# A change to a kernel

A Trainium2 kernel in Tile. Each change is traced through the code before it is run; then its result is given, and at the end why.

## The inputs

From the reference program:

~~~python
D_MODEL = 1024
BATCH = 1
SEQ = 1024
DEPTH = 1
GRID_W = 64
CTX_LEN = 256
D_HYENA = D_MODEL // 2
SHORT_CONV = 3
FILTER_BANDS = 16
FILTER_EMB = 1 + 2 * FILTER_BANDS
FILTER_ORDER = 64
DECAY_TARGET = 1e-2
FAST_DECAY_PCT = 0.3
SLOW_DECAY_PCT = 1.5
HEAD_DIM = 64
D_ATTN = D_MODEL // 2
N_HEADS = D_ATTN // HEAD_DIM
N_KV_HEADS = N_HEADS // 4
GQA_GROUP = N_HEADS // N_KV_HEADS
D_KV = N_KV_HEADS * HEAD_DIM
WINDOW = 128
BLOCK = 128
NB_SIDE = WINDOW // BLOCK
KEYS_PER_BLOCK = (2 * NB_SIDE + 1) * BLOCK
ROPE_BASE = 10000.0
NEG_INF = -1e30
N_BRANCHES = 2
IN_SPLITS = (3 * D_HYENA, 3 * D_HYENA + D_ATTN, 3 * D_HYENA + D_ATTN + D_KV, 3 * D_HYENA + D_ATTN + 2 * D_KV)
IN_COLS = IN_SPLITS[-1] + N_BRANCHES * D_MODEL
N_GROUPS = 4
EXPERTS_PER_GROUP = 4
N_EXPERTS = N_GROUPS * EXPERTS_PER_GROUP
TOP_K = 2
D_EXPERT = D_MODEL // 4
LN_EPS = 1e-5
DEEPNORM_ALPHA = (2.0 * DEPTH) ** 0.25
DEEPNORM_BETA = (8.0 * DEPTH) ** -0.25
~~~

The reference program's inputs, by name, type and shape:

~~~text
x: float32 [1, 1024, 1024]
c: float32 [1, 1024]
ctx: float32 [1, 256, 1024]
c_ctx: float32 [1024]
ada_w: float32 [1, 1024, 6144]
ada_b: float32 [1, 6144]
w_in: float32 [1, 1024, 4352]
hy_conv_w: float32 [1, 3, 1, 1536]
hy_conv_b: float32 [1, 1536]
hy_w1: float32 [1, 33, 64]
hy_b1: float32 [1, 64]
hy_w2: float32 [1, 64, 64]
hy_b2: float32 [1, 64]
hy_w3: float32 [1, 64, 64]
hy_b3: float32 [1, 64]
hy_w4: float32 [1, 64, 1024]
hy_freq: float32 [1, 64]
hy_bias: float32 [1, 512]
attn_sinks: float32 [1, 8]
w_branch_hy: float32 [1, 512, 1024]
w_branch_attn: float32 [1, 512, 1024]
w_out: float32 [1, 1024, 1024]
ln1_g: float32 [1, 1024]
ln1_b: float32 [1, 1024]
w_group: float32 [1, 1024, 4]
b_group: float32 [1, 4]
w_router: float32 [1, 1024, 16]
b_router: float32 [1, 16]
w_gate_e: float32 [1, 16, 1024, 256]
w_up_e: float32 [1, 16, 1024, 256]
w_down_e: float32 [1, 16, 256, 1024]
ln2_g: float32 [1, 1024]
ln2_b: float32 [1, 1024]
~~~

## The kernel

This version passes the check below. Parts that the changes do not touch are left out, as marked.

~~~python
import math
import numpy as np
from contextlib import ExitStack
import concourse.bass as bass
import concourse.tile as tile
from concourse import mybir
F32 = mybir.dt.float32
F32R = mybir.dt.float32r
BF16 = mybir.dt.bfloat16
I32 = mybir.dt.int32
AF = mybir.ActivationFunctionType
OP = mybir.AluOpType
AX = mybir.AxisListType.X
PSUM = bass.MemoryType.PSUM
DRAM = bass.MemoryType.DRAM
P = 128
# ... lines 17 to 19 left out
KD = 8
CTX = 256
DH = 512
NE = 16
DE = 256
# ... lines 25 to 30 stand in the diff
NEG = -1e30
PI = math.pi
# ... lines 33 to 49 left out
    C, S = np.cos(np.outer(t, th)), np.sin(np.outer(t, th))
# ... lines 51 to 62 left out
def _constants():
    f32 = np.float32
    c = {}
    fw = np.zeros((7, 128, 2, 3, 128), f32)
# ... lines 67 to 77 left out
    c["k_fw"], c["k_iv"] = fw.reshape(7, 128, 768), iv.reshape(7, 128, 1024)
    pf = np.zeros((128, 2, 2, 4, 128), f32)
    pi = np.zeros((128, 2, 2, 256), f32)
    for i, phi in enumerate((0, PI)):
        V, Vs, Ha, Hb, G = _packed(phi)
        for s, m in enumerate((V, Vs, Ha, Hb)):
            pf[:, i, 0, s], pf[:, i, 1, s] = _hl(m)
        G = G / 16
        pi[:, i, 0], pi[:, i, 1] = _hl(np.concatenate([G, G if i == 0 else -G], 1))
    c["k_pf"], c["k_pi"] = pf.reshape(128, 2048), pi.reshape(128, 1024)
    tt = np.linspace(0.0, 1.0, L).astype(f32)
    w = (f32(2.0 * PI) * np.arange(L, dtype=f32) / f32(L)).astype(f32)
    bands = np.linspace(1e-4, 15.0, 16).astype(f32)
    bw = (bands[None] * w[:, None]).astype(f32).astype(np.float64)
    z = np.concatenate([tt[:, None], np.cos(bw), -np.sin(bw)], 1).astype(f32)
# ... lines 93 to 99 stand in the diff
    ang = ang.astype(f32).astype(np.float64)
    pair = (np.arange(128) % 64) // 2
    sgn = np.where(np.arange(128) % 2 == 0, -1.0, 1.0)
    c["k_rope"] = np.stack([np.cos(ang).T[pair], np.sin(ang).T[pair] * sgn[:, None]], 1).astype(f32).reshape(128, 2048)
    q, kk = np.arange(128)[:, None], np.arange(128)[None]
    prev, nxt = np.where(kk >= q, 0.0, NEG), np.where(kk <= q, 0.0, NEG)
    z128 = np.zeros((128, 128))
    masks = np.concatenate([z128, z128, prev, z128, nxt, z128, z128, prev, z128, z128, z128, z128, z128, z128, nxt], 1)
    c["k_mask"] = masks.astype(f32)
    small = np.zeros((128, 128 + 128 + 16 + 4 + 16 + 16 + 3), f32)
# ... lines 110 to 120 left out
def _arrays(inp):
# ... lines 122 to 125 left out
    a["ada_w"] = g["ada_w"][0]
    col = lambda v: v.reshape(-1, 128).T
# ... lines 128 to 130 left out
    a["cols"] = np.concatenate(
        [np.stack([col(g["c"][0]), col(g["c_ctx"])], 2).reshape(128, 16), col(ab[:2048]),
         col(cw[0]), col(cw[1]), col(cw[2]), col(g["hy_conv_b"][0]), col(g["hy_bias"][0]),
         dup(g["hy_b1"][0]), dup(g["hy_b2"][0]), dup(g["hy_b3"][0]), dup(g["hy_freq"][0])], 1)
    a["rows"] = np.stack([g["ln1_g"][0], g["ln1_b"][0], g["ln2_g"][0], g["ln2_b"][0]])
# ... lines 136 to 148 stand in the diff
    a["w_out"] = g["w_out"][0]
    wr = np.concatenate([g["w_group"][0], g["w_router"][0]], 1)
    a["w_rt"] = wr.reshape(8, 128, 20).transpose(1, 0, 2).reshape(128, 160)
    e4 = lambda w: w.reshape(NE, 8, 128, DE).transpose(0, 2, 1, 3)
    gu = np.stack([e4(g["w_gate_e"][0]), e4(g["w_up_e"][0])], 3)
    a["w_gu"] = gu.reshape(NE * 128, 8 * 512)
    a["w_dn"] = g["w_down_e"][0].reshape(NE, 2, 128, D).transpose(0, 2, 1, 3).reshape(NE * 128, 2 * D)
    return {k: np.ascontiguousarray(v) for k, v in a.items()}
def weave(*streams):
    st = [[g, float(n), 0] for g, n in streams]
    while st:
        st.sort(key=lambda s: s[2] / s[1])
        s = st[0]
        try:
            next(s[0])
            s[2] += 1
        except StopIteration:
            st.remove(s)
def run(g):
    for _ in g:
        pass
class K:
    def __init__(self, tc, A, out, dbg=None):
        self.tc, self.nc, self.A, self.out = tc, tc.nc, A, out
# ... lines 173 to 178 left out
        mm(ps, whi, xhi, start=first, stop=False)
        mm(ps, whi, xlo, start=False, stop=False)
        mm(ps, wlo, xhi, start=False, stop=last)
# ... lines 182 to 192 left out
    def build(self):
        tc, nc, A = self.tc, self.nc, self.A
        with ExitStack() as es:
            cst = es.enter_context(tc.tile_pool(name="cst", bufs=1, reuse_waits="tile"))
            self.dram = es.enter_context(tc.tile_pool(name="dram", bufs=1, space=DRAM, reuse_waits="tile"))
            self.sml = es.enter_context(tc.tile_pool(name="sml", bufs=4, reuse_waits="tile"))
# ... lines 199 to 203 left out
            cols = cst.tile([P, 16 + 16 + 48 + 4 + 4], F32, name="cols")
            nc.sync.dma_start(cols, A["cols"])
            self.cols = cols
# ... lines 207 to 215 left out
            self.onec = cst.tile([P, 1], F32, name="onec")
            nc.vector.memset(self.onec, 1.0)
            self.nrm = cst.tile([P, 4], F32, name="nrm")
            dt = lambda s, n: self.dram.tile(s, F32, name=n)
            self.d_gate = [dt([P, 1024], f"d_gate{i}") for i in range(16)]
# ... lines 221 to 227 stand in the diff
            self.d_ids = dt([NE * ROWS_E, 1], "d_ids")
            self.d_ov = self.dram.tile([NOV, 2], I32, name="d_ov")
            self.d_hy = [dt([P, 1024], f"d_hy{i}") for i in range(4)]
            self.d_row = dt([4, 1024], "d_row")
            with tc.tile_pool(name="hT", bufs=1, side="right", reuse_waits="tile") as hp:
                self.hT = [[hp.tile([P, 1024], F32R, name=f"hT{s}{k}") for k in range(KD)] for s in range(2)]
                cps = ExitStack()
                cp = cps.enter_context(tc.tile_pool(name="cT", bufs=1, side="right", reuse_waits="tile"))
                self.cT = [[cp.tile([P, 2, 256], F32R, name=f"cT{s}{k}") for k in range(4)] for s in range(2)]
# ... lines 237 to 245 stand in the diff
            self.phase_moe()
    def phase_start(self):
        tc, nc, A = self.tc, self.nc, self.A
        with ExitStack() as es:
# ... lines 250 to 255 stand in the diff
                nc.sync.dma_start(x, A["x"][t * P:(t + 1) * P])
                mu, rs = self.stats(sb, x, f"x{t}")
                n = sb.tile([P, 1024], F32, name=f"xn{t}", tag="xn", bufs=8)
                nc.vector.tensor_scalar(n, x, mu, rs, op0=OP.subtract, op1=OP.mult)
                xn.append(n)
            s2 = sb.tile([P, 8, 2], F32, name="s2", bufs=1)
            nc.scalar.activation(s2, cols[:, :16].rearrange("p (k c) -> p k c", c=2), AF.Silu)
            self.silc = self.sml.tile([P, 8], F32, name="silc", bufs=1)
            nc.vector.tensor_copy(self.silc, s2[:, :, 0])
            pm = ps.tile([P, 16, 2], F32, name="pm", bufs=1)
            for k in range(KD):
                w = sb.tile([P, 2048], F32, name=f"aw{k}", tag="aw", bufs=3)
                nc.sync.dma_start(w, A["ada_w"][k * P:(k + 1) * P, :2048])
                for j in range(16):
                    nc.tensor.matmul(pm[:, j], w[:, j * P:(j + 1) * P], s2[:, k], start=(k == 0 and j == 0),
                                     stop=(k == KD - 1), skip_group_check=True)
            ad = self.sml.tile([P, 16, 2], F32, name="ad", bufs=1)
            nc.vector.tensor_add(ad, pm, cols[:, 16:32].unsqueeze(2).to_broadcast([P, 16, 2]))
            nc.vector.tensor_scalar(ad[:, 8:], ad[:, 8:], 1.0, None, op0=OP.add)
            for g in range(2):
                for k in range(KD):
                    pt = ps.tile([P, 512], F32, name="pt")
                    for i in range(4):
# ... lines 279 to 285 stand in the diff
                nc.sync.dma_start(x, A["ctx"][t * P:(t + 1) * P])
                mu, rs = self.stats(sb, x, f"c{t}")
                n = sb.tile([P, 1024], F32, name=f"cn{t}", tag="xn", bufs=8)
                nc.vector.tensor_scalar(n, x, mu, rs, op0=OP.subtract, op1=OP.mult)
                cn.append(n)
            for k in range(4):
                pt = ps.tile([P, 512], F32, name="pt")
                for kk in range(2):
                    for i in range(2):
                        o = kk * 256 + i * P
                        nc.tensor.transpose(pt[:, o:o + P], cn[i][:, (2 * k + kk) * P:(2 * k + kk + 1) * P], self.ident)
                for kk in range(2):
                    self.mod_split(sb, pt[:, kk * 256:(kk + 1) * 256], ad, 2 * k + kk, 1,
                                   self.cT[0][k][:, kk], self.cT[1][k][:, kk])
    def mod_split(self, sb, pt, ad, k, c, hi, lo):
        nc = self.nc
        t = sb.tile([P, 512], F32, name="hm", tag="hm", bufs=3)
        t = t[:, :pt.shape[-1]]
# ... lines 304 to 319 stand in the diff
            for h in range(2):
                pt = ps.tile([P, 512], F32, name="pf", tag="pf")
                nc.tensor.matmul(pt, hw[:kk, l * P:(l + 1) * P], cur[:, h * 512:(h + 1) * 512], start=True, stop=True)
                nc.scalar.activation(arg[:, h * 512:(h + 1) * 512], pt, AF.Identity, bias=fb[:, l:l + 1], scale=fr)
            t = sb.tile([P, 1024], F32, name=f"tn{l}", tag="tn", bufs=1)
            nc.vector.tensor_scalar(t, arg, 1.0 / (2 * PI), MAGIC, op0=OP.mult, op1=OP.add)
            nc.vector.tensor_scalar(t, t, MAGIC, None, op0=OP.subtract)
            nc.vector.scalar_tensor_tensor(arg, t, -TWO_PI_HI, arg, op0=OP.mult, op1=OP.add)
            nc.vector.scalar_tensor_tensor(arg, t, -TWO_PI_LO, arg, op0=OP.mult, op1=OP.add)
            nc.vector.tensor_scalar(arg, arg, 3.1415925, -3.1415925, op0=OP.min, op1=OP.max)
# ... lines 330 to 369 stand in the diff
        self.split(hi, lo, raw)
        return hi, lo
    def proj(self, pp, w, cb, ctx=None):
        whi, wlo = w
        for g in range(2):
            ps = pp.tile([P, 512], F32, name="pj", tag="pj")
            for k in range(KD):
                self.mm3(ps, whi[:, k], wlo[:, k], self.hT[0][k][:, g * 512:(g + 1) * 512],
                         self.hT[1][k][:, g * 512:(g + 1) * 512], k == 0, k == KD - 1)
            cb(g, ps)
            yield
        if ctx is not None:
            ps = pp.tile([P, 512], F32, name="pjc", tag="pj")
            for k in range(KD):
                self.mm3(ps[:, :256], whi[:, k], wlo[:, k], self.cT[0][k // 2][:, k % 2], self.cT[1][k // 2][:, k % 2],
                         k == 0, k == KD - 1)
            ctx(ps[:, :256])
            yield
    def att_tiles(self, at):
# ... lines 389 to 395 stand in the diff
            sb = es.enter_context(tc.tile_pool(name="qk_sb", bufs=1, reuse_waits="tile"))
            pp = es.enter_context(tc.tile_pool(name="qk_ps", bufs=3, space=PSUM, reuse_waits="tile"))
# ... lines 398 to 407 left out
            run(self.proj(pp, self.load_w(A["w_in"][16], "k"),
                          lambda g, ps: nc.scalar.activation(kb[:, g * 512:(g + 1) * 512], ps, AF.Copy),
                          lambda ps: nc.scalar.activation(kb[:, 1024:], ps, AF.Copy)))
            rotate(kb)
            for v in range(2):
                for o in range(2):
                    src = kb[v * 64:(v + 1) * 64]
                    own, hi, lo = slice(v * 64, v * 64 + 64), self.kk[0][v], self.kk[1][v]
                    dst = own if o == 0 else slice(64 - v * 64, 128 - v * 64)
                    nc.scalar.activation(hi[dst], src, AF.Copy)
                    nc.vector.tensor_sub(lo[dst], src, hi[own].bitcast(F32))
            vb = sb.tile([P, 1280], F32, name="vb", tag="kvb")
            run(self.proj(pp, self.load_w(A["w_in"][17], "v"),
                          lambda g, ps: nc.scalar.activation(vb[:, g * 512:(g + 1) * 512], ps, AF.Copy),
                          lambda ps: nc.scalar.activation(vb[:, 1024:], ps, AF.Copy)))
            for t0 in range(0, 10, 4):
                n = min(4, 10 - t0)
                pt = pp.tile([P, 4, 2, 64], F32, name="vtp", tag="pt", bufs=2)
                for i in range(n):
                    nc.tensor.transpose(pt[:, i].rearrange("p v c -> p (v c)"), vb[:, (t0 + i) * P:(t0 + i + 1) * P],
                                        self.ident)
# ... lines 429 to 435 stand in the diff
                rotate(qb)
                for v in range(2):
                    own, oth = slice(v * 64, v * 64 + 64), slice(64 - v * 64, 128 - v * 64)
                    q = self.qs[2 * c + v]
# ... lines 440 to 511 stand in the diff
            W = min(n + 2, 8) * P - k0
            kv = c // 2
            sp = pp.tile([P, 1536], F32, name="sp", tag="sp", bufs=1)
            for a in range(2):
                win = sp[:, 512 - W:512] if a == 0 else sp[:, 1024:1024 + W]
                ctx = sp[:, 512:768] if a == 0 else sp[:, 768:1024]
                q = self.qs[2 * c + a][:, n * P:(n + 1) * P]
# ... lines 519 to 526 stand in the diff
                src = sp[:, 512 - W:768] if a == 0 else sp[:, 768:1024 + W]
                if a == 0:
# ... lines 529 to 531 left out
                nc.vector.tensor_tensor_reduce(p[:, a, :T], src, mk[:, o:o + T], 1.0, self.sink[:, h0 + a:h0 + a + 1],
                                               OP.add, OP.max, m[:, a:a + 1])
            nc.vector.tensor_scalar(m[:, 2:4], m[:, 0:2], -1.0, None, op0=OP.mult)
            nc.vector.tensor_sub(m[:, 4:6], self.sink[:, h0:h0 + 2], m[:, 0:2])
            for a in range(2):
                nc.scalar.activation(p[:, a, :T], p[:, a, :T], AF.Exp, bias=m[:, 2 + a:3 + a], accum_out=m[:, 6 + a:7 + a])
            nc.scalar.activation(m[:, 4:6], m[:, 4:6], AF.Exp)
            nc.vector.tensor_add(m[:, 6:8], m[:, 6:8], m[:, 4:6])
            nc.vector.reciprocal(m[:, 6:8], m[:, 6:8])
            for a in range(2):
                nc.gpsimd.tensor_scalar(p[:, a, :T], p[:, a, :T], m[:, 6 + a:7 + a], None, op0=OP.mult)
            st[i] = (p, k0, W)
        def values(i):
# ... lines 545 to 549 left out
            po = pp.tile([P, 256], F32, name="po", tag="po", bufs=1)
            first = True
            for j0 in range(0, len(ch), 2):
                g = ch[j0:j0 + 2]
                pt = pp.tile([P, 512], F32, name="pt", tag="pt", bufs=2)
                for i2, cc in enumerate(g):
                    for a in range(2):
                        o = i2 * 256 + a * P
                        nc.tensor.transpose(pt[:, o:o + P], p[:, a, cc[a]:cc[a] + P], self.ident)
# ... lines 559 to 561 left out
                nc.scalar.activation(th[:, :N], pt[:, :N], AF.Copy)
                nc.vector.tensor_sub(tl[:, :N], pt[:, :N], th[:, :N].bitcast(F32))
                for i2, cc in enumerate(g):
                    for x in (th, tl):
# ... lines 566 to 580 stand in the diff
            yield
            if i > 0:
                values(i - 1)
            yield
# ... lines 585 to 601 stand in the diff
        stt = nc.vector.scalar_tensor_tensor
        def pair(z, n):
            h, l = R2(n + "h"), R2(n + "l")
            self.split(h, l, z)
            return h, l
        def tree_c(T):
            AB, ab, cn = T8("AB"), T4("ab"), T2("cn")
            add(AB[:, :4], T[:, :4], T[:, 4:])
            sub(AB[:, 4:], T[:, :4], T[:, 4:])
            add(ab[:, :2], AB[:, 0:2], AB[:, 2:4])
            sub(ab[:, 2:], AB[:, 0:2], AB[:, 2:4])
            add(cn[:, 0], ab[:, 0], ab[:, 1])
            sub(cn[:, 1], ab[:, 0], ab[:, 1])
            m = T2("m")
# ... lines 616 to 650 left out
        def load_g(i):
            G = sb.tile([P, 2, 2, 256], F32R, name=f"G{i}", tag="G", bufs=2)
# ... lines 653 to 666 left out
        def inv(i, Y):
            G = load_g(i)
            h, l = Y
            ps = pp.tile([P, 2, 256], F32, name="inv", tag="iv", bufs=2)
            for c in range(2):
                cs = slice(c * P, (c + 1) * P)
# ... lines 673 to 675 left out
        def combine(pl, mi, w):
            nd, m, e = T4("nd"), T2("cm"), T2("ce")
            mf, ef = m.rearrange("p a b -> p (a b)"), e.rearrange("p a b -> p (a b)")
            copy(m, mi, AF.Copy)
            n2 = nd.rearrange("p (h c) x -> p h c x", h=2)
            add(n2[:, 0], pl, m)
            sub(m, pl, m)
            mv, ev = (x.rearrange("p c (r t) -> p c r t", r=2) for x in (m, e))
            copy(ev[:, :, 0], mv[:, :, 1], AF.Copy, scale=math.sin(w))
# ... lines 685 to 691 stand in the diff
            V = T8("V")
            for t in range(0, 8, 2):
                ps = bank("vt")
                for i in range(2):
                    for c in range(2):
                        o = (t + i) * P
                        nc.tensor.transpose(ps[:, i, c * P:(c + 1) * P],
# ... lines 699 to 706 stand in the diff
            nB = []
            for i in range(2):
                Y = leaf(4 + i, lv[i], lh[i])
                yield
                nB.append(inv(4 + i, Y))
                yield
# ... lines 713 to 719 stand in the diff
            hh, hl = pair(lh[3], "zh")
            vh, vl = pair(lv[3], "zv")
            Yd = T2("Yd")
            for i in range(2):
                ps = bank("pk")
                for s in range(2):
                    self.mm3(ps[:, s], PF[:, i, 0, 2 + s], PF[:, i, 1, 2 + s], hh[:, i], hl[:, i], True, True)
                H = T2("H")
                copy(H, ps, AF.Copy)
                ps = bank("pk")
                for s in range(2):
                    self.mm3(ps[:, s], PF[:, i, 0, s], PF[:, i, 1, s], vh[:, i], vl[:, i], True, True)
                t = T2("t1")
                mul(t, ps, H)
# ... lines 734 to 738 left out
            for c in range(2):
                cs = slice(c * P, (c + 1) * P)
                for i in range(2):
                    self.mm3(c256[:, c], Yh[:, i, cs], Yl[:, i, cs], PG[:, i, 0], PG[:, i, 1], i == 0, i == 1)
            m, c512 = T2("cm"), T4("c512")
            copy(m, n256, AF.Copy)
            add(c512[:, 0:2], c256, m)
            sub(c512[:, 2:4], c256, m)
            yield
            cy = T8("cy")
            nBv = nB.rearrange("p (h c) (r t) -> p h c r t", h=2, r=2)
            for J, op in ((0, add), (1, sub)):
                for j in range(2):
# ... lines 752 to 759 stand in the diff
            N = []
            for s in range(2):
                zh, zv = tree_n2(Hn, s), tree_n2(V, s)
                pm = []
                for i in range(2):
                    Y = leaf(2 * s + i, zv[i], zh[i])
                    yield
                    pm.append(inv(2 * s + i, Y))
                    yield
                N.append(combine(pm[0], pm[1], PI / 8 if s == 0 else 5 * PI / 8))
            d, ff = T4("d"), T4("ff")
            sub(d, N[0], N[1])
            add(N[0], N[0], N[1])
            dv = d.rearrange("p (h c) (r t) -> p h c r t", h=2, r=2)
            fv = ff.rearrange("p (R c) (h t) -> p R c h t", R=2, h=2)
# ... lines 775 to 781 stand in the diff
                add(o, cy[:, 4 * R:4 * R + 2].rearrange("p c (h t) -> p c h t", h=2), pr(lo[:, :, :, R]))
                stt(y[:, :, R * 512 + 256:R * 512 + 512], ff[:, 2 * R:2 * R + 2], S, cy[:, 4 * R + 2:4 * R + 4],
                    op0=OP.mult, op1=OP.add)
            yield
            for c in range(2):
                g = 2 * f + c
                v, x0 = T4("v2"), T4("x0")
                v, x0 = (a.rearrange("p a b -> p (a b)") for a in (v, x0))
                nc.sync.dma_start(v, self.d_v[g])
                nc.sync.dma_start(x0, self.d_x0[g])
# ... lines 792 to 798 stand in the diff
        with tc.tile_pool(name="mg", bufs=1, side="right", reuse_waits="tile") as mp:
            mg = [[mp.tile([P, 1024], F32R, name=f"mg{s}{k}") for k in range(8)] for s in range(2)]
            with ExitStack() as es:
                self.wpools(es)
                sb = es.enter_context(tc.tile_pool(name="m_sb", bufs=2, reuse_waits="tile"))
                pp = es.enter_context(tc.tile_pool(name="m_ps", bufs=2, space=PSUM, reuse_waits="tile"))
                yb = [[sb.tile([P, 1024], F32R, name=f"yb{s}{k}", bufs=1) for k in range(8)] for s in range(2)]
                for k in (4, 5, 6, 7, 0, 1, 2, 3):
                    r = sb.tile([P, 1024], F32, name="yr", tag="yr")
                    nc.sync.dma_start(r, self.d_hy[k] if k < 4 else self.d_at[k - 4])
                    self.split(yb[0][k], yb[1][k], r)
                for j in range(8):
                    w = self.load_w(A["w_br"][j], f"b{j}")
# ... lines 812 to 817 left out
                    for h in range(2):
                        hs = slice(h * 512, (h + 1) * 512)
# ... lines 820 to 835 left out
    def phase_out(self, mg):
        tc, nc, A = self.tc, self.nc, self.A
# ... lines 838 to 842 left out
        with ExitStack() as es:
            wo_p = es.enter_context(tc.tile_pool(name="wo", bufs=1, reuse_waits="tile"))
            sb = es.enter_context(tc.tile_pool(name="o_sb", bufs=2, reuse_waits="tile"))
            pp = es.enter_context(tc.tile_pool(name="o_ps", bufs=2, space=PSUM, reuse_waits="tile"))
# ... lines 847 to 856 left out
            wr = wo_p.tile([P, 8, 20], F32, name="wr")
# ... lines 858 to 863 left out
            for t in range(NT):
# ... lines 865 to 867 left out
                for h in range(2):
                    hs = slice(h * 512, (h + 1) * 512)
                    ps = pp.tile([P, 512], F32, name="po", tag="po", bufs=3)
# ... lines 871 to 876 left out
                x1 = sb.tile([P, 1024], F32, name="x1", tag="x1")
# ... lines 878 to 886 left out
                for q in range(2):
                    pt = pp.tile([P, 4, P], F32, name="pt", tag="pt", bufs=2)
# ... lines 889 to 902 left out
    def route(self, pp, lg, t0, t1):
        nc, sml = self.nc, self.sml
        G = t1 - t0
# ... lines 906 to 927 left out
        pr, ig = new([G, 4, 4]), new([G, 4])
# ... lines 929 to 968 left out
    def plan_rest(self, sb, pp):
# ... lines 970 to 974 left out
        fb = sb.tile([P, 1], BF16, name="ovf", bufs=1)
# ... lines 976 to 983 left out
        at = sb.tile([P, 1], I32, name="ova", bufs=1)
# ... lines 985 to 1003 left out
    def rest(self, g2):
        tc, nc, A = self.tc, self.nc, self.A
        ds = bass.ds
        n = nc.values_load(self.nov[0:1, 0:1], min_val=0, max_val=16)
        with ExitStack() as es:
            sb = es.enter_context(tc.tile_pool(name="v_sb", bufs=1))
            pp = es.enter_context(tc.tile_pool(name="v_ps", bufs=1, space=PSUM))
            with tc.For_i(0, n) as i:
# ... lines 1012 to 1023 left out
                pt = pp.tile([P, 8, P], F32, name="vpt")
# ... lines 1025 to 1039 left out
                for h in range(2):
                    hs = slice(h * 512, (h + 1) * 512)
# ... lines 1042 to 1047 left out
    def phase_moe(self):
        tc, nc, A = self.tc, self.nc, self.A
        es0 = ExitStack()
        g2 = self.brow(es0.enter_context(tc.tile_pool(name="g2", bufs=1)), self.d_row[3], "g2")
        with ExitStack() as es:
            sb = es.enter_context(tc.tile_pool(name="e_sb", bufs=2, reuse_waits="tile"))
            pp = es.enter_context(tc.tile_pool(name="e_ps", bufs=2, space=PSUM, reuse_waits="tile"))
# ... lines 1055 to 1063 left out
            for e in range(NE):
                raw = []
# ... lines 1066 to 1078 left out
    def expert(self, pp, sb, toki, idi, w, g2):
# ... lines 1080 to 1089 left out
        for k in range(4):
            pt = pp.tile([P, 2, 256], F32, name="pt", tag="pt", bufs=2)
# ... lines 1092 to 1108 left out
        hh = sb.tile([P, 2, 256], F32R, name="hh", tag="hh")
        hl = sb.tile([P, 2, 256], F32R, name="hl", tag="hl")
        self.split(hh, hl, sg)
        for s in range(2):
            y = sb.tile([P, 1024], F32, name="y", tag="y", bufs=3)
            for h in range(2):
                hs = slice(h * 512, (h + 1) * 512)
                ps = pp.tile([P, 512], F32, name="py", tag="py", bufs=2)
# ... lines 1117 to 1122 left out
    def final(self):
        tc, nc, A = self.tc, self.nc, self.A
        stt = nc.vector.scalar_tensor_tensor
        with ExitStack() as es:
            sb = es.enter_context(tc.tile_pool(name="f_sb", bufs=2, reuse_waits="tile"))
            lg_ = self.brow(sb, A["rows"][2], "l2g")
            lb_ = self.brow(sb, A["rows"][3], "l2b")
            for t in range(NT):
                x1 = sb.tile([P, 1024], F32, name="x1", bufs=8)
# ... lines 1132 to 1150 left out
    A = {n: nc.dram_tensor(n, a.shape, mybir.dt.from_np(a.dtype), kind="ExternalInput").ap() for n, a in arrays.items()}
# ... lines 1152 to 1156 left out
~~~

## The check

Each version is built for the chip and then run in the instruction-level simulator with its race detector on. The run must end, and the outputs must be finite and agree with the reference within bounds. A version can fail by a data race, a semaphore race, a deadlock, NaN or inf, wrong values, a read of memory that it has not written, or a refusal by the build. The simulator fills memory that was never written with NaN and refuses most reads of bytes that still belong to an earlier tile. Tile gives a tile its slot at its first write; tiles of one tag take their slots in the order in which the code first writes them, while other ready work may be reordered; a deadlock over slots is found when the kernel is built.

## Change 1, to the kernel above

~~~diff
--- before.py
+++ after.py
@@ -25,6 +25,7 @@
 CAP = 256
 ROWS_E = 1024
 PAD_ID = 2048
+NG_A = 6
 NOV = 96
 LN_EPS = 1e-5
 ALPHA = 2.0 ** 0.25
@@ -93,7 +94,8 @@
     c["k_z"] = np.concatenate([z.T, z[::-1].T], 0).astype(f32)
     deltas = np.abs(np.linspace(math.log(1e-2) / 1.5, math.log(1e-2) / 0.3, DH).astype(f32))
     dec = np.exp(-(tt[:, None] * deltas[None]).astype(f32).astype(np.float64)).astype(f32)
-    c["k_dec"] = np.stack([dec, dec[::-1]], 0).reshape(2, 8, 128, DH).transpose(1, 2, 0, 3).reshape(8, 128, 2 * DH)
+    dec = np.stack([dec, dec[::-1]], 0).reshape(2, 8, 128, 2, 256)
+    c["k_dec"] = dec.transpose(1, 3, 2, 0, 4).reshape(8, 2, 128, 512)
     pos = np.arange(L)
     inv = (f32(10000.0) ** (-np.arange(0, 32, 2, dtype=f32) / f32(32))).astype(f32)
     ang = np.concatenate([(pos // 64).astype(f32)[:, None] * inv, (pos % 64).astype(f32)[:, None] * inv], 1)
@@ -136,13 +138,14 @@
     a["srow"] = np.concatenate([g["b_group"][0], g["b_router"][0], g["attn_sinks"][0]])[None]
     a["ada_b2"] = ab[2048:].reshape(4, 1, 1024)
     a["w_in"] = g["w_in"][0].reshape(8, 128, 34, 128).transpose(2, 1, 0, 3).reshape(34, 128, 1024)
-    hw = np.zeros((128, 128 * 3 + 512), g["hy_w1"].dtype)
+    hw = np.zeros((128, 128 * 3 + 1024), g["hy_w1"].dtype)
     w1 = g["hy_w1"][0]
     hw[:33, :64], hw[33:66, 64:128] = w1, w1
     for i, n in enumerate(("hy_w2", "hy_w3")):
         o = 128 * (i + 1)
         hw[:64, o:o + 64], hw[64:, o + 64:o + 128] = g[n][0], g[n][0]
-    hw[:64, 384:], hw[64:, 384:] = g["hy_w4"][0][:, :512], g["hy_w4"][0][:, 512:]
+    w4 = hw[:, 384:].reshape(128, 2, 2, 256)
+    w4[:64, :, 0], w4[64:, :, 1] = (g["hy_w4"][0][:, s * 512:(s + 1) * 512].reshape(64, 2, 256) for s in range(2))
     a["hyw"] = hw
     wb = np.concatenate([g["w_branch_hy"][0], g["w_branch_attn"][0]], 0)
     a["w_br"] = wb.reshape(8, 128, 8, 128).transpose(2, 1, 0, 3).reshape(8, 128, 1024)
@@ -221,7 +224,7 @@
             self.d_v = [dt([P, 1024], f"d_v{i}") for i in range(4)]
             self.d_x0 = [dt([P, 1024], f"d_x0{i}") for i in range(4)]
             self.d_at = [dt([P, 1024], f"d_at{i}") for i in range(4)]
-            self.d_h = [[dt([P, 8 * 256], f"d_h{i}{j}") for j in range(2)] for i in range(2)]
+            self.d_hd = dt([P, 1024], "d_hd")
             self.d_x1 = [dt([P, 1024], f"d_x1{i}") for i in range(8)]
             self.d_h2 = dt([L, D], "d_h2")
             self.d_y = dt([2 * L, D], "d_y")
@@ -237,9 +240,7 @@
                 self.phase_start()
                 with tc.tile_pool(name="att", bufs=1, reuse_waits="tile") as at:
                     self.att_tiles(at)
-                    self.phase_qkv()
-                    cps.close()
-                    self.phase_u()
+                    self.phase_qkv(cps)
                     self.phase_att()
                 self.phase_hyena()
             self.phase_merge()
@@ -250,6 +251,7 @@
             sb = es.enter_context(tc.tile_pool(name="st_sb", bufs=2, reuse_waits="tile"))
             ps = es.enter_context(tc.tile_pool(name="st_ps", bufs=2, space=PSUM, reuse_waits="tile"))
             cols = self.cols
+            self.filter_mlp(sb, ps)
             xn = []
             for t in range(NT):
                 x = sb.tile([P, 1024], F32, name=f"x{t}", tag="x", bufs=3)
@@ -279,7 +281,6 @@
                         nc.tensor.transpose(pt[:, i * P:(i + 1) * P], xn[4 * g + i][:, k * P:(k + 1) * P], self.ident)
                     self.mod_split(sb, pt, ad, k, 0, self.hT[0][k][:, g * 512:(g + 1) * 512],
                                    self.hT[1][k][:, g * 512:(g + 1) * 512])
-            self.filter_time(sb, ps)
             cn = []
             for t in range(2):
                 x = sb.tile([P, 1024], F32, name=f"cx{t}", tag="x", bufs=3)
@@ -304,16 +305,15 @@
         nc.scalar.activation(t, pt, AF.Identity, bias=ad[:, k, c:c + 1], scale=ad[:, 8 + k, c:c + 1])
         nc.vector.tensor_copy(hi, t)
         nc.vector.tensor_sub(lo, t, hi.bitcast(F32))
-    def filter_time(self, sb, ps):
+    def filter_mlp(self, sb, ps):
         nc, A, cols = self.nc, self.A, self.cols
         z = sb.tile([66, 1024], F32, name="z", bufs=1)
-        nc.sync.dma_start(z, A["k_z"])
-        hw = sb.tile([P, 896], F32, name="hw", bufs=1)
-        nc.sync.dma_start(hw, A["hyw"])
-        o = 16 + 16 + 36 + 12 + 4
-        fr = cols[:, o + 3:o + 4]
+        nc.scalar.dma_start(z, A["k_z"])
+        hw = sb.tile([P, 384], F32, name="hw", bufs=1)
+        nc.scalar.dma_start(hw, A["hyw"][:, :384])
+        fr = cols[:, 87:88]
         fb = sb.tile([P, 3], F32, name="fb", bufs=1)
-        nc.vector.tensor_scalar(fb, cols[:, o:o + 3], fr, None, op0=OP.mult)
+        nc.vector.tensor_scalar(fb, cols[:, 84:87], fr, None, op0=OP.mult)
         cur, kk = z, 66
         for l in range(3):
             arg = sb.tile([P, 1024], F32, name=f"arg{l}", tag="arg", bufs=1)
@@ -330,40 +330,13 @@
             cur = sb.tile([P, 1024], F32, name=f"hd{l}", tag="hd", bufs=1)
             nc.scalar.activation(cur, arg, AF.Sin)
             kk = P
-        acc = sb.tile([P, 512], F32, name="acc", bufs=1)
-        for j in range(8):
-            dec = sb.tile([P, 2, 512], F32, name="dec", bufs=2)
-            nc.sync.dma_start(dec, A["k_dec"][j].rearrange("p (s c) -> p s c", s=2))
-            f = sb.tile([P, 2, 512], F32, name="fw", bufs=2)
-            sq = sb.tile([P, 2, 512], F32, name="sq", bufs=1)
-            for s in range(2):
-                pt = ps.tile([P, 512], F32, name="pf", tag="pf")
-                nc.tensor.matmul(pt, cur[s * 64:(s + 1) * 64, j * P:(j + 1) * P], hw[s * 64:(s + 1) * 64, 384:],
-                                 start=True, stop=True)
-                nc.vector.tensor_mul(f[:, s], pt, dec[:, s])
-                nc.scalar.activation(sq[:, s], f[:, s], AF.Square)
-            hh = sb.tile([P, 2, 512], F32, name="hh", bufs=1)
-            nc.vector.tensor_add(hh[:, 0], f[:, 0], f[:, 1])
-            nc.vector.tensor_sub(hh[:, 1], f[:, 0], f[:, 1])
-            for i in range(2):
-                for c in range(2):
-                    nc.gpsimd.dma_start(self.d_h[i][c][:, j * 256:(j + 1) * 256], hh[:, i, c * 256:(c + 1) * 256])
-            if j == 0:
-                nc.gpsimd.tensor_tensor(acc, sq[:, 0], sq[:, 1], op=OP.add)
-            else:
-                nc.gpsimd.tensor_tensor(acc, acc, sq[:, 0], op=OP.add)
-                nc.gpsimd.tensor_tensor(acc, acc, sq[:, 1], op=OP.add)
-        pn = ps.tile([P, 4], F32, name="pn", bufs=1)
-        for c in range(4):
-            nc.tensor.matmul(pn[:, c:c + 1], acc[:, c * P:(c + 1) * P], self.onec, start=True, stop=True)
-        nc.vector.tensor_scalar(self.nrm, pn, 1e-6, None, op0=OP.add)
-        nc.scalar.activation(self.nrm, self.nrm, AF.Sqrt)
-        nc.vector.reciprocal(self.nrm, self.nrm)
-    def wpools(self, es):
+        nc.sync.dma_start(self.d_hd, cur)
+    def wpools(self, es, wr_bufs=2):
+        self.wr_bufs = wr_bufs
         self.wp = es.enter_context(self.tc.tile_pool(name="wp", bufs=2, reuse_waits="tile"))
     def load_w(self, src, nm):
         nc = self.nc
-        raw = self.wp.tile([P, 8, P], F32, name="wr" + nm, tag="wr")
+        raw = self.wp.tile([P, 8, P], F32, name="wr" + nm, tag="wr", bufs=self.wr_bufs)
         nc.sync.dma_start(raw, src.rearrange("p (k c) -> p k c", k=8))
         hi = self.wp.tile([P, 8, P], F32R, name="wh" + nm, tag="wh")
         lo = self.wp.tile([P, 8, P], F32R, name="wl" + nm, tag="wl")
@@ -389,7 +362,7 @@
         self.kk = [[at.tile([P, 1280], F32R, name=f"kk{s}{v}") for v in range(2)] for s in range(2)]
         self.vst = at.tile([P, 10, 2, P], F32R, name="vst")
         self.qs = [at.tile([P, 1024], F32R, name=f"qs{h}") for h in range(8)]
-    def phase_qkv(self):
+    def phase_qkv(self, cps):
         tc, nc, A = self.tc, self.nc, self.A
         with ExitStack() as es:
             self.wpools(es)
@@ -429,7 +402,10 @@
                 hi, lo = self.vst[:, t0:t0 + n, :, :64], self.vst[:, t0:t0 + n, :, 64:]
                 nc.scalar.activation(hi, pt[:, :n], AF.Copy)
                 nc.vector.tensor_sub(lo, pt[:, :n], hi.bitcast(F32))
+            cps.close()
+            ap = es.enter_context(tc.tile_pool(name="ad2", bufs=1, side="right", reuse_waits="tile"))
             for c in range(4):
+                self.mod_row(ap, pp, c)
                 qb = sb.tile([P, 1024], F32, name=f"qb{c}", tag="qb", bufs=2)
                 run(self.proj(pp, self.load_w(A["w_in"][12 + c], f"q{c}"),
                               lambda g, ps: nc.scalar.activation(qb[:, g * 512:(g + 1) * 512], ps, AF.Copy)))
@@ -440,72 +416,68 @@
                     nc.scalar.activation(q[own], qb[own], AF.Copy, scale=0.125)
                     nc.vector.scalar_tensor_tensor(q[oth], qb[own], 0.125, q[own].bitcast(F32), op0=OP.mult,
                                                    op1=OP.subtract)
-    def phase_u(self):
-        tc, nc, A, cols = self.tc, self.nc, self.A, self.cols
-        with ExitStack() as es:
-            self.wpools(es)
-            sb = es.enter_context(tc.tile_pool(name="u_sb", bufs=2, reuse_waits="tile"))
-            pp = es.enter_context(tc.tile_pool(name="u_ps", bufs=3, space=PSUM, reuse_waits="tile"))
-            def conv(j, tag, bufs):
-                u = sb.tile([P, 1026], F32, name=f"u{j}", tag="u", bufs=2)
-                o = sb.tile([P, 1024], F32, name=f"o{j}", tag=tag, bufs=bufs)
-                nc.gpsimd.memset(u[:, 0:1], 0.0)
-                nc.gpsimd.memset(u[:, 1025:1026], 0.0)
-                w = [cols[:, 32 + 12 * i + j:33 + 12 * i + j] for i in range(4)]
-                def cb(g, ps):
-                    nc.scalar.activation(u[:, 1 + g * 512:1 + (g + 1) * 512], ps, AF.Copy)
-                    nc.scalar.activation(o[:, g * 512:(g + 1) * 512], ps, AF.Identity, bias=w[3], scale=w[1])
-                run(self.proj(pp, self.load_w(A["w_in"][j], f"u{j}"), cb))
-                nc.vector.scalar_tensor_tensor(o, u[:, 0:1024], w[0], o, op0=OP.mult, op1=OP.add)
-                nc.vector.scalar_tensor_tensor(o, u[:, 2:1026], w[2], o, op0=OP.mult, op1=OP.add)
-                return o
-            for c in range(4):
-                x1 = conv(4 + c, "x1", 1)
-                v = conv(8 + c, "vv", 2)
-                nc.vector.tensor_mul(v, v, x1)
-                nc.gpsimd.dma_start(self.d_v[c], v)
-                x0 = conv(c, "vv", 2)
-                nc.gpsimd.dma_start(self.d_x0[c], x0)
-            pr = es.enter_context(tc.tile_pool(name="ad_ps", bufs=2, space=PSUM, reuse_waits="tile"))
-            for i in range(4):
-                acc = sb.tile([P, 1024], F32, name=f"ac{i}", tag="ac", bufs=1)
-                nc.gpsimd.memset(acc, 0.0)
-                nc.sync.dma_start(acc[0:1], A["ada_b2"][i])
-                for k in range(KD):
-                    w = sb.tile([P, 1024], F32, name="aw2", tag="aw2", bufs=3)
-                    nc.sync.dma_start(w, A["ada_w"][k * P:(k + 1) * P, 2048 + i * 1024:3072 + i * 1024])
-                    nc.vector.scalar_tensor_tensor(acc, w, self.silc[:, k:k + 1], acc, op0=OP.mult, op1=OP.add)
-                row = sb.tile([1, 1024], F32, name=f"row{i}", tag="row", bufs=1)
-                for h in range(2):
-                    p1 = pr.tile([1, 512], F32, name="p1")
-                    nc.tensor.matmul(p1, self.onec, acc[:, h * 512:(h + 1) * 512], start=True, stop=True)
-                    nc.scalar.activation(row[:, h * 512:(h + 1) * 512], p1, AF.Identity, bias=1.0 if i == 2 else 0.0)
-                nc.gpsimd.dma_start(self.d_row[i:i + 1], row)
+    def mod_row(self, sb, pp, i):
+        nc, A = self.nc, self.A
+        acc = sb.tile([P, 1024], F32, name=f"ac{i}", tag="ac")
+        nc.gpsimd.memset(acc, 0.0)
+        nc.sync.dma_start(acc[0:1], A["ada_b2"][i])
+        for k in range(KD):
+            w = sb.tile([P, 1024], F32, name="aw2", tag="aw2", bufs=2)
+            nc.sync.dma_start(w, A["ada_w"][k * P:(k + 1) * P, 2048 + i * 1024:3072 + i * 1024])
+            nc.vector.scalar_tensor_tensor(acc, w, self.silc[:, k:k + 1], acc, op0=OP.mult, op1=OP.add)
+        for h in range(2):
+            hs = slice(h * 512, (h + 1) * 512)
+            row = sb.tile([1, 512], F32, name=f"row{i}", tag="row")
+            p1 = pp.tile([1, 512], F32, name="p1", tag="p1", bufs=1)
+            nc.tensor.matmul(p1, self.onec, acc[:, hs], start=True, stop=True)
+            nc.scalar.activation(row, p1, AF.Identity, bias=1.0 if i == 2 else 0.0)
+            nc.sync.dma_start(self.d_row[i:i + 1, hs], row)
+    def conv_all(self, pp, sb):
+        nc, A, cols = self.nc, self.A, self.cols
+        def conv(j):
+            u = sb.tile([P, 1026], F32, name=f"u{j}", tag="u", bufs=1)
+            o = sb.tile([P, 1024], F32, name=f"o{j}", tag="o", bufs=3)
+            nc.gpsimd.memset(u[:, 0:1], 0.0)
+            nc.gpsimd.memset(u[:, 1025:1026], 0.0)
+            w = [cols[:, 32 + 12 * i + j:33 + 12 * i + j] for i in range(4)]
+            def cb(g, ps):
+                nc.scalar.activation(u[:, 1 + g * 512:1 + (g + 1) * 512], ps, AF.Copy)
+                nc.scalar.activation(o[:, g * 512:(g + 1) * 512], ps, AF.Identity, bias=w[3], scale=w[1])
+            yield from self.proj(pp, self.load_w(A["w_in"][j], f"u{j}"), cb)
+            nc.vector.scalar_tensor_tensor(o, u[:, 0:1024], w[0], o, op0=OP.mult, op1=OP.add)
+            nc.vector.scalar_tensor_tensor(o, u[:, 2:1026], w[2], o, op0=OP.mult, op1=OP.add)
+            return o
+        for c in range(4):
+            x1 = yield from conv(4 + c)
+            v = yield from conv(8 + c)
+            nc.vector.tensor_mul(v, v, x1)
+            nc.sync.dma_start(self.d_v[c], v)
+            x0 = yield from conv(c)
+            nc.sync.dma_start(self.d_x0[c], x0)
     def gates(self, pp, sb, js):
         nc = self.nc
         for j in js:
             def cb(g, ps, j=j):
                 o = sb.tile([P, 512], F32, name="go", tag="go", bufs=2)
                 nc.scalar.activation(o, ps, AF.Copy)
-                nc.gpsimd.dma_start(self.d_gate[j][:, g * 512:(g + 1) * 512], o)
+                nc.sync.dma_start(self.d_gate[j][:, g * 512:(g + 1) * 512], o)
             w = self.load_w(self.A["w_in"][18 + j], f"g{j}")
             yield from self.proj(pp, w, cb)
     def phase_att(self):
         tc, nc, A = self.tc, self.nc, self.A
         with ExitStack() as es:
-            self.wpools(es)
+            self.wpools(es, 1)
             sb = es.enter_context(tc.tile_pool(name="at_sb", bufs=2, reuse_waits="tile"))
             pp = es.enter_context(tc.tile_pool(name="at_ps", bufs=2, space=PSUM, reuse_waits="tile"))
             mk = sb.tile([P, 1920], BF16, name="mk", bufs=1)
-            for i in range(2):
-                mf = sb.tile([P, 960], F32, name="mf", tag="mf", bufs=1)
-                nc.sync.dma_start(mf, A["k_mask"][:, i * 960:(i + 1) * 960])
-                nc.vector.tensor_copy(mk[:, i * 960:(i + 1) * 960], mf)
-            weave((self.attend(pp, sb, mk), 65), (self.gates(pp, sb, range(8)), 16))
+            nc.gpsimd.dma_start(mk, A["k_mask"])
+            def fill():
+                yield from self.conv_all(pp, sb)
+                yield from self.gates(pp, sb, range(NG_A))
+            weave((self.attend(pp, sb, mk), 66), (fill(), 24 + 2 * NG_A))
     def attend(self, pp, sb, mk):
         nc = self.nc
         st = {}
-        y = {}
         def scores(i):
             c, n = divmod(i, 8)
             k0 = max(n - 1, 0) * P
@@ -519,8 +491,8 @@
                 for dst, src in ((win, slice(k0, k0 + W)), (ctx, slice(1024, 1280))):
                     for s in range(2):
                         nc.tensor.matmul(dst, q, self.kk[s][kv][:, src], start=(s == 0), stop=(s == 1))
-            p = sb.tile([P, 2, 640], F32, name="p", tag="p", bufs=2)
-            m = sb.tile([P, 8], F32, name="m", tag="m", bufs=2)
+            p = sb.tile([P, 2, 640], F32, name="p", tag="p", bufs=3)
+            m = sb.tile([P, 8], F32, name="m", tag="m", bufs=4)
             T = W + 256
             h0 = 2 * c
             for a in range(2):
@@ -566,15 +538,12 @@
                         last = j0 + i2 == len(ch) - 1 and x is tl
                         nc.tensor.matmul(po, self.vst[:, cc[2], kv], x[:, i2 * 256:(i2 + 1) * 256], start=first, stop=last)
                         first = False
-            if n == 0:
-                y[c] = sb.tile([P, 1024], F32, name=f"y{c}", tag="y", bufs=2)
+            y = sb.tile([P, P], F32, name="y", tag="y", bufs=2)
             t = sb.tile([64, 256], F32, name="yt", tag="yt", bufs=2)
             nc.scalar.activation(t, po[64:128], AF.Copy)
             for a in range(2):
-                nc.vector.tensor_add(y[c][a * 64:(a + 1) * 64, n * P:(n + 1) * P], po[:64, a * P:(a + 1) * P],
-                                     t[:, a * P:(a + 1) * P])
-            if n == 7:
-                nc.gpsimd.dma_start(self.d_at[c], y[c])
+                nc.vector.tensor_add(y[a * 64:(a + 1) * 64], po[:64, a * P:(a + 1) * P], t[:, a * P:(a + 1) * P])
+            nc.sync.dma_start(self.d_at[c][:, n * P:(n + 1) * P], y)
         for i in range(33):
             if i < 32:
                 scores(i)
@@ -585,17 +554,17 @@
     def phase_hyena(self):
         tc, nc = self.tc, self.nc
         with ExitStack() as es:
-            self.wpools(es)
+            self.wpools(es, 1)
             sb = es.enter_context(tc.tile_pool(name="hy_sb", bufs=2, reuse_waits="tile"))
             pp = es.enter_context(tc.tile_pool(name="hy_ps", bufs=2, space=PSUM, reuse_waits="tile"))
-            weave((self.hyena(pp, sb), 60), (self.gates(pp, sb, range(8, 16)), 16))
+            weave((self.hyena(pp, sb), 78), (self.gates(pp, sb, range(NG_A, 16)), 32 - 2 * NG_A))
     def hyena(self, pp, sb):
         nc, A = self.nc, self.A
-        T8 = lambda n: sb.tile([P, 8, 256], F32, name=n, tag="P8", bufs=4)
+        T8 = lambda n: sb.tile([P, 8, 256], F32, name=n, tag="P8", bufs=5)
         T4 = lambda n: sb.tile([P, 4, 256], F32, name=n, tag="P4", bufs=6)
-        T2 = lambda n: sb.tile([P, 2, 256], F32, name=n, tag="P2", bufs=6)
+        T2 = lambda n: sb.tile([P, 2, 256], F32, name=n, tag="P2", bufs=7)
         T1 = lambda n: sb.tile([P, 256], F32, name=n, tag="P1", bufs=2)
-        R2 = lambda n: sb.tile([P, 2, 256], F32R, name=n, tag="R2", bufs=6)
+        R2 = lambda n: sb.tile([P, 2, 256], F32R, name=n, tag="R2", bufs=8)
         bank = lambda n: pp.tile([P, 2, 256], F32, name=n, tag="fw", bufs=3)
         S = math.sqrt(0.5)
         add, sub, mul, copy = nc.vector.tensor_add, nc.vector.tensor_sub, nc.vector.tensor_mul, nc.scalar.activation
@@ -685,7 +654,35 @@
             copy(ev[:, :, 1], mv[:, :, 0], AF.Copy, scale=-math.sin(w))
             stt(n2[:, 1], m, math.cos(w), e, op0=OP.mult, op1=OP.add)
             return nd
+        hd = sb.tile([P, 1024], F32, name="hd", tag="P4", bufs=6)
+        nc.sync.dma_start(hd, self.d_hd)
         for f in range(2):
+            Hp, Hn = T8("Hp"), T8("Hn")
+            w4 = sb.tile([P, 512], F32, name="w4", bufs=1)
+            nc.sync.dma_start(w4, A["hyw"][:, 384 + f * 512:896 + f * 512])
+            acc = sb.tile([P, 2, 256], F32, name="acc", tag="acc", bufs=1)
+            for j in range(8):
+                dec, sq = T2("dec"), T2("sq")
+                nc.sync.dma_start(dec.rearrange("p a b -> p (a b)"), A["k_dec"][j, f])
+                ps = bank("fi")
+                nc.tensor.matmul(ps.rearrange("p a b -> p (a b)"), hd[:, j * P:(j + 1) * P], w4, start=True, stop=True)
+                mul(dec, ps, dec)
+                copy(sq, dec, AF.Square)
+                add(Hp[:, j], dec[:, 0], dec[:, 1])
+                sub(Hn[:, j], dec[:, 0], dec[:, 1])
+                if j == 0:
+                    nc.gpsimd.tensor_copy(acc, sq)
+                else:
+                    nc.gpsimd.tensor_tensor(acc, acc, sq, op=OP.add)
+                yield
+            pn = pp.tile([P, 2], F32, name="pn", tag="fw", bufs=3)
+            for c in range(2):
+                for s in range(2):
+                    nc.tensor.matmul(pn[:, c:c + 1], acc[:, s, c * P:(c + 1) * P], self.onec, start=(s == 0), stop=(s == 1))
+            nrm = self.nrm[:, 2 * f:2 * f + 2]
+            nc.vector.tensor_scalar(nrm, pn, 1e-6, None, op0=OP.add)
+            copy(nrm, nrm, AF.Sqrt)
+            nc.vector.reciprocal(nrm, nrm)
             vp = [T4(f"vp{c}") for c in range(2)]
             for c in range(2):
                 nc.sync.dma_start(vp[c].rearrange("p a b -> p (a b)"), self.d_v[2 * f + c])
@@ -699,8 +696,6 @@
                                             vp[c].rearrange("p a b -> p (a b)")[:, o:o + P], self.ident)
                 copy(V[:, t:t + 2], ps, AF.Copy)
             yield
-            Hp = T8("Hp")
-            nc.sync.dma_start(Hp.rearrange("p a b -> p (a b)"), self.d_h[0][f])
             lh = tree_c(Hp)
             lv = tree_c(V)
             yield
@@ -713,7 +708,7 @@
             nB = combine(nB[0], nB[1], PI / 4)
             Y = leaf(6, lv[2], lh[2])
             yield
-            PF = sb.tile([P, 2, 2, 4, P], F32R, name="PF", tag="P8", bufs=4)
+            PF = sb.tile([P, 2, 2, 4, P], F32R, name="PF", tag="P8", bufs=5)
             nc.gpsimd.dma_start(PF.rearrange("p a b c d -> p (a b c d)"), A["k_pf"])
             PG = sb.tile([P, 2, 2, 256], F32R, name="PG", tag="P4", bufs=6)
             nc.gpsimd.dma_start(PG.rearrange("p a b c -> p (a b c)"), A["k_pi"])
@@ -752,8 +747,6 @@
                     o = cy[:, 4 * J + 2 * j:4 * J + 2 * j + 2].rearrange("p c (h t) -> p c h t", h=2)
                     x = c512[:, 2 * j:2 * j + 2].rearrange("p c (h t) -> p c h t", h=2)
                     op(o, x, nBv[:, :, :, j].rearrange("p h c t -> p c h t"))
-            Hn = T8("Hn")
-            nc.sync.dma_start(Hn.rearrange("p a b -> p (a b)"), self.d_h[1][f])
             tree_n1(Hn)
             tree_n1(V)
             yield
@@ -775,7 +768,7 @@
             pr = lambda x: x.rearrange("p h c t -> p c h t")
             add(fv[:, 0], pr(dv[:, :, :, 0]), pr(dv[:, :, :, 1]))
             sub(fv[:, 1], pr(dv[:, :, :, 1]), pr(dv[:, :, :, 0]))
-            y = sb.tile([P, 2, 1024], F32, name="yhy", tag="P8", bufs=4)
+            y = sb.tile([P, 2, 1024], F32, name="yhy", tag="P8", bufs=5)
             lo = N[0].rearrange("p (h c) (r t) -> p h c r t", h=2, r=2)
             for R in range(2):
                 o = y[:, :, R * 512:R * 512 + 256].rearrange("p c (h t) -> p c h t", h=2)
@@ -792,7 +785,7 @@
                 copy(v, v, AF.Copy, scale=self.cols[:, 80 + g:81 + g])
                 stt(y[:, c], y[:, c], self.nrm[:, g:g + 1], v, op0=OP.mult, op1=OP.add)
                 mul(y[:, c], y[:, c], x0)
-                nc.gpsimd.dma_start(self.d_hy[g], y[:, c])
+                nc.sync.dma_start(self.d_hy[g], y[:, c])
             yield
     def phase_merge(self):
         tc, nc, A = self.tc, self.nc, self.A
~~~

### Trace

1. Hunks in order.
- `NG_A = 6`; `k_dec` becomes [j, f, p, s·256+c]; `hyw` is 1408 wide with a block-diagonal `w4`.
- `d_h` gives way to `d_hd`; `phase_u` goes; `cps` closes inside `phase_qkv`.
- `filter_mlp` runs first, loads from the ACT queue, stores `cur` to `d_hd`.
- `wr` takes `wr_bufs`; right-side pool `ad2`; `mod_row` with PSUM tag `p1`.
- `conv_all` (`u` 1, `o` 3) is woven with attention; stores move to `nc.sync`.
- `mk` by casting DMA; `p` 3, `m` 4; `y` per block.
- Hyena: P8 5, P2 7, R2 8; `hd` on P4; `w4`, `acc`, `pn` on `fw`; `Hp`, `Hn` built in place.

2. Does the host write to `w4` reach `hw`? `hw[:, 384:]` is (128, 1024) with unit step in the last axis, and `reshape(128, 2, 2, 256)` only splits that axis, so numpy returns a view. Column 384 + f·512 + s·256 + c holds `hy_w4[:, s·512 + f·256 + c]` on rows s·64 to s·64+63, and zero on the others. The load `384 + f * 512:896 + f * 512` covers 384:896 and 896:1408, inside 1408.

3. Filter values. The matmul contracts 128 rows of `hd[:, j*P:(j+1)*P]` with `w4`; the zeros leave half s equal to the old K=64 product. `dec` is [s, j, p, f, c], and `transpose(1, 3, 2, 0, 4)` gives [j, f, p, s, c], matching `ps[:, s]`. For f=1, j=7: time rows 896 to 1023, channels 256 to 511, into `Hp[:, 7]`, where the old `d_h[0][1][:, 1792:2048]` landed. The output is 512 fp32, one bank. `mul(dec, ps, dec)` has one PSUM input.

4. Norm. `acc` is first written by `tensor_copy(acc, sq)` at j=0, all in SBUF, so GpSimd is legal. Does the second `start` in `pn` spoil column 0? The order is (c0,s0) start, (c0,s1) stop, (c1,s0) start, (c1,s1). The Trainium skill, "PSUM — Partial Sum Buffer", states that a first matmul clears bits, not data, and that matmuls complete in program order. Column 0 is finished before the clear. `nrm[:, 2f + c]` is channel block g = 2f+c, written before `stt(y[:, c], ...)` reads it in the same trip.

5. `filter_mlp`. The old o = 16+16+36+12+4 = 84 gives 84:87 and 87:88, as now. The layers read `hw[:kk, l*P:(l+1)*P]` up to column 384. `cols` is loaded in `build` beforehand. The Trainium skill, "DMA: Bandwidth & Descriptors", allows plain DMAs from ACT and puts casts on GpSimd, so `z`, `hw` and the fp32-to-bf16 `mk` load are on legal queues; all 1920 columns of `mk` are written. The stores moved to `nc.sync` are F32 to F32, with no cast.

6. `mod_row`. `cT` is last read by the `v` projection, traced before `cps.close()`. On the right side `cT` is the top pool above `hT`, and `ad2` takes its place: `ac` 4 + `aw2` 8 + `row` 2 = 14 KiB against 16 KiB. `acc` is zeroed, row 0 loaded, then eight products added. Trips i=0..3, h=0..1 fill all of `d_row`. With one slot of `row` and `p1`, trip h=1 needs only the readers of h=0, which depend on nothing later. PSUM: `pj` 3 + `pt` 2 + `p1` 1 = 6 banks. `rotate` is left out, so its banks cannot be counted; two are free for it.

7. `conv_all`. Tag `o`: `x1` and `v` are live together; `x0` takes the third slot; `x1` is released by `tensor_mul(v, v, x1)`. On trip c=1 the next `x1` takes that slot, and the next `v` waits only for a store. `u` is released by the two `scalar_tensor_tensor` lines before the next memsets. Its columns 0, 1:1025 and 1025 are all written. One `wr` slot is freed by `split`. `at_ps` holds `sp` 3 + `po` 1 + `pt` 2 + `pj` 2 = 8 banks, and the convolution adds no tag. Gates 0..5 and 6..15 cover all 16; the weave counts 66, 36, 78 and 20 steer only the interleave, since each generator runs to its end.

8. Attention output. a=0 and a=1 fill partitions 0:64 and 64:128 of `y`. Trips (c=0, n=0) to (c=3, n=7) write columns 0:128 to 896:1024 of each `d_at[c]`, disjoint and complete before merge reads the tile.

9. Removed blocks. `filter_time`, `phase_u` and the `d_h` loads held no explicit waits; their orderings were tile dependencies. The new pairs include `d_hd` write and `hd` read, and `d_v`/`d_x0` writes in attention and reads in hyena, each on one named DRAM tile, with the write traced first.

10. Slots in hyena. Can `hd`, held through all of f=0, starve P4? Printed peaks: `hd`, two `ab`, `nd` = 4; `hd`, `nB`, `PG`, `c512` = 4, or 6 if both `ab` survive; `hd`, `N[0]`, `N[1]`, `d`, `ff` = 5 of 6. `v2` and `x0` follow at the latest once `N[0]` and `ff` are released by the writes of `y`. Temporaries of `tree_n1`, `tree_n2` and `leaf` are left out. P8: `Hp`, `Hn`, `V` and two `AB` = 5 of 5; the only addition to the old set is the early `Hn`, met by the fifth slot. `dec` and `sq` use 2 of 7 P2 slots per trip.

11. SBUF, against about 208 KiB usable per the Trainium skill, "SBUF — State Buffer". Attention: `hT` 64, `att` 20+10+32 = 62, `wp` 20, `mk` 3.75, `p` 15, `y` 1, `yt` 2, `u` 4, `o` 12, `go` 4: about 188 KiB, without `th`, `tl`, `cst`, `sml`; growth is about 6.5 KiB. Hyena: 64 + 20 + P8 40 + P4 24 + P2 14 + R2 16 + `G` 8 + `w4` 2 + `acc` 2 + `go` 4 = 194 KiB of about 208 KiB. Growth is −4+8+2+4+2+2 = 14 KiB. The about 14 KiB left must hold the `k_fw` tile of `leaf`, `cst` and `sml`, whose lines are left out, so the total cannot be formed.

12. Weighing. No printed line gives a wrong index, an unwritten read, an illegal operand or a slot cycle. Open points rest on unseen lines: hyena SBUF first, then the banks of `qk_ps`, both build refusals, then P4 slots, a build-time deadlock. The riskiest new access is the f=1 matmul reading `hd`, loaded once before the loop; `hd = sb.tile([P, 1024], F32, name="hd", tag="P4", bufs=6)` keeps its slot until that read, with printed peaks within six. The forecast is a pass, with a refusal for space as the main alternative.

Verdict before the run: it passes the check (chance of passing: 54 in 100).

### Result

The version passed the check.

## Why change 1 passed

A near version failed with a data race:

~~~text
PsumBankConflict: PSUM bank conflict (core 0): PE WRITE(fi_4525) and the earlier PE WRITE(fi_4525) both use PSUM bank 0, partitions 0-31, and nothing orders them: the earlier instruction is PE instruction #2305 and engine PE is only synchronized with PE instructions through #2296. PSUM collision: two Tensor Engine matmuls from different row tiles (stationary operands at SBUF partitions 0 and 64, tiling mode 64x128) write the same PSUM bank quadrant (partitions 0-127 and 0-127) without ordering. The PE array runs different row tiles of one tiling mode concurrently; on trn2 this is NRT error 1004 (PSUM_COLLISION) at 4 or more fp32 columns per matmul and silently wrong sums at 1-2 columns.
[cut]
~~~

From that version to this one:

~~~diff
--- before.py
+++ after.py
@@ -139,5 +139,5 @@
     a["ada_b2"] = ab[2048:].reshape(4, 1, 1024)
     a["w_in"] = g["w_in"][0].reshape(8, 128, 34, 128).transpose(2, 1, 0, 3).reshape(34, 128, 1024)
-    hw = np.zeros((128, 128 * 3 + 512), g["hy_w1"].dtype)
+    hw = np.zeros((128, 128 * 3 + 1024), g["hy_w1"].dtype)
     w1 = g["hy_w1"][0]
     hw[:33, :64], hw[33:66, 64:128] = w1, w1
@@ -145,5 +145,6 @@
         o = 128 * (i + 1)
         hw[:64, o:o + 64], hw[64:, o + 64:o + 128] = g[n][0], g[n][0]
-    hw[:64, 384:], hw[64:, 384:] = g["hy_w4"][0][:, :512], g["hy_w4"][0][:, 512:]
+    w4 = hw[:, 384:].reshape(128, 2, 2, 256)
+    w4[:64, :, 0], w4[64:, :, 1] = (g["hy_w4"][0][:, s * 512:(s + 1) * 512].reshape(64, 2, 256) for s in range(2))
     a["hyw"] = hw
     wb = np.concatenate([g["w_branch_hy"][0], g["w_branch_attn"][0]], 0)
@@ -656,8 +657,8 @@
         hd = sb.tile([P, 1024], F32, name="hd", tag="P4", bufs=6)
         nc.sync.dma_start(hd, self.d_hd)
-        w4 = sb.tile([P, 512], F32, name="w4", bufs=1)
-        nc.sync.dma_start(w4, A["hyw"][:, 384:])
         for f in range(2):
             Hp, Hn = T8("Hp"), T8("Hn")
+            w4 = sb.tile([P, 512], F32, name="w4", bufs=1)
+            nc.sync.dma_start(w4, A["hyw"][:, 384 + f * 512:896 + f * 512])
             acc = sb.tile([P, 2, 256], F32, name="acc", tag="acc", bufs=1)
             for j in range(8):
@@ -665,7 +666,5 @@
                 nc.sync.dma_start(dec.rearrange("p a b -> p (a b)"), A["k_dec"][j, f])
                 ps = bank("fi")
-                for s in range(2):
-                    nc.tensor.matmul(ps[:, s], hd[s * 64:(s + 1) * 64, j * P:(j + 1) * P],
-                                     w4[s * 64:(s + 1) * 64, f * 256:(f + 1) * 256], start=True, stop=True)
+                nc.tensor.matmul(ps.rearrange("p a b -> p (a b)"), hd[:, j * P:(j + 1) * P], w4, start=True, stop=True)
                 mul(dec, ps, dec)
                 copy(sq, dec, AF.Square)
~~~

The exposed place was the filter's last matmul, moved into `hyena`, where both halves s now share one tile `ps = bank("fi")`: 2×256 fp32, a single bank.

The near version filled it with two matmuls on `hd[s * 64:(s + 1) * 64, ...]`. Its message names two PE writes to `fi_4525`, bank 0, with stationary operands at partitions 0 and 64 in mode 64x128, and instruction #2305 beyond the sync point #2296. The rule comes from the message: different row tiles of one tiling mode may not write the same bank quadrant at once, and software must order them. Disjoint columns do not help. At 256 columns each, the message's rule gives error 1004 on a chip (not run).

The kernel before the change had the same row split, but took `pt = ps.tile([P, 512], ...)` inside the `s` loop, so each row tile had its own tile.

This version issues `nc.tensor.matmul(ps.rearrange("p a b -> p (a b)"), hd[:, j * P:(j + 1) * P], w4, start=True, stop=True)`: one 128-row write of 512 columns, with no second writer. The zeroed `hw`, with `w4[:64, :, 0]` and `w4[64:, :, 1]` filled, keeps each half equal to the old product, and the load `384 + f * 512:896 + f * 512` picks half f.

The trace in hindsight. The forecast was right. Steps 2 and 3 decided it by checking the block-diagonal `w4` and the single matmul, but only for values and bank size. The row-tile hazard that this matmul avoids was never raised, and step 12 named the slot of `hd` as the riskiest point instead.

Step 11, "growth is about 6.5 KiB": −4 −3.75 +5 −7 +4 +12 = 6.25 KiB, about 6.3 with `m` and the extra columns of `u`.

Steps 6, 10 and 11 rested on left-out lines (`rotate`, `tree_n1`, `tree_n2`, `leaf`, `cst`, `sml`). The pass settles them: SBUF and the `qk_ps` banks fit, and six P4 slots build without deadlock.

To carry over. When a change packs matmul outputs that had separate PSUM tiles into one bank, check the start partitions of their stationary operands. Writes from different row tiles of one tiling mode to the same bank quadrant conflict unless they are ordered; separate tiles, or one full-height matmul with zero-padded weights, avoid this.
